# A change to a kernel

A Trainium2 kernel in Tile. Each change is traced through the code before it is run; then its result is given, and at the end why.

## The inputs

From the reference program:

~~~python
D_MODEL = 1024
BATCH = 1
SEQ = 512
DEPTH = 1
MLA_HEADS = 8
MLA_Q_RANK = 384
MLA_KV_RANK = 256
MLA_NOPE = 64
MLA_ROPE = 32
MLA_V = 64
ROPE_BASE = 10000.0
DIFF_HEADS = 4
DIFF_D = 64
IN_SPLITS = (MLA_Q_RANK, MLA_KV_RANK, MLA_ROPE,
             2 * DIFF_HEADS * DIFF_D, 2 * DIFF_HEADS * DIFF_D, DIFF_HEADS * 2 * DIFF_D)
IN_WIDTH = sum(IN_SPLITS)
IN_OFFSETS = tuple(int(v) for v in np.cumsum(IN_SPLITS)[:-1])
REL_BUCKETS = 32
REL_MAX_DIST = 128
MEM_LEN = 256
MEM_HEADS = 4
MEM_HEAD_DIM = D_MODEL // MEM_HEADS
D_FF = 2816
Q_BLOCK = 128
ALPHA = (2.0 * DEPTH) ** 0.25
BETA = (8.0 * DEPTH) ** -0.25
LN_EPS = 1e-5
RMS_EPS = 1e-6
kernel_name = "hybrid_mla_diffattn_macaron_deepnorm"
~~~

The reference program's inputs, by name, type and shape:

~~~text
x: float32 [1, 512, 1024]
mem: float32 [1, 256, 1024]
rel_bias: float32 [32, 8]
ffn1_w1: float32 [1, 1024, 2816]
ffn1_w3: float32 [1, 1024, 2816]
ffn1_w2: float32 [1, 2816, 1024]
ln1_g: float32 [1, 1024]
ln1_b: float32 [1, 1024]
w_in: float32 [1, 1024, 2208]
q_norm_g: float32 [1, 384]
kv_norm_g: float32 [1, 256]
w_q_b: float32 [1, 384, 768]
w_kv_b: float32 [1, 256, 1024]
lam_q1: float32 [1, 64]
lam_k1: float32 [1, 64]
lam_q2: float32 [1, 64]
lam_k2: float32 [1, 64]
diff_norm_g: float32 [1, 128]
w_gate: float32 [1, 1024, 2048]
b_gate: float32 [1, 2048]
w_up_mla: float32 [1, 512, 1024]
w_up_diff: float32 [1, 512, 1024]
w_o: float32 [1, 1024, 1024]
ln2_g: float32 [1, 1024]
ln2_b: float32 [1, 1024]
mem_w_q: float32 [1, 1024, 1024]
mem_w_kv: float32 [1, 1024, 2048]
mem_w_o: float32 [1, 1024, 1024]
ln3_g: float32 [1, 1024]
ln3_b: float32 [1, 1024]
ffn2_w1: float32 [1, 1024, 2816]
ffn2_w3: float32 [1, 1024, 2816]
ffn2_w2: float32 [1, 2816, 1024]
ln4_g: float32 [1, 1024]
ln4_b: float32 [1, 1024]
~~~

## The kernel

This version passes the check below. Parts that the changes do not touch are left out, as marked.

~~~python
import math
from contextlib import ExitStack
import numpy as np
import concourse.bass as bass
import concourse.tile as tile
from concourse import mybir
from concourse._compat import with_exitstack
F32 = mybir.dt.float32
F32R = mybir.dt.float32r
AF = mybir.ActivationFunctionType
ALU = mybir.AluOpType
AX = mybir.AxisListType
PSUM = bass.MemoryType.PSUM
DRAM = bass.MemoryType.DRAM
P = 128
D = 1024
S = 512
NT = S // P
KT = D // P
FF = 2816
NF = FF // P
ALPHA = 2.0 ** 0.25
LN_EPS = 1e-5
RMS_EPS = 1e-6
LAM_INIT = 0.8 - 0.6 * math.exp(0.0)
MLA_SCALE = 96.0 ** -0.5
DIFF_SCALE = 64.0 ** -0.5
MEM_SCALE = 256.0 ** -0.5
NEG = -1e30
REL = 640
SWAP = [(i + 16) % 32 for i in range(32)]
def f32(ap):
    return ap.bitcast(F32)
HOP = 150.0
class Op:
    def __init__(self, forms, outs, ins):
        self.forms, self.end = forms, None
        self.reads, self.writes = ({x.tensor.name for x in aps} for aps in (ins, outs))
class Mark:
    def __init__(self):
        self.floor, self.ops = math.inf, ()
    @property
    def at(self):
        return max([self.floor] + [math.inf if op.end is None else op.end + HOP for op in self.ops])
class Issue:
    def __init__(self):
        self.clock, self.fibers, self.count = 0.0, [], 0
        self.free, self.ready, self.pending = {}, {}, []
    def pe(self, call, out, *ins):
        for op in self.conflicts(Op((), [out], ins)):
            self.hurry(op)
        call()
        self.clock += max(math.prod(out.shape[1:]) / 2.4 + 2.5, 107.0)
        self.ready[out.tensor.name] = self.clock + 60.0
    def push(self, forms, outs, ins):
        op = Op(forms, outs, ins)
        op.deps = set(self.conflicts(op))
        self.pending.append(op)
    def conflicts(self, op):
        return [p for p in self.pending if p.writes & (op.reads | op.writes) or p.reads & op.writes]
    def best(self, op):
        data = max([0.0] + [self.ready.get(n, 0.0) + HOP for n in op.reads | op.writes])
        return min(((max(self.free.get(e, 0.0), data), e, ns, lag, call) for e, ns, lag, call in op.forms), key=lambda f: f[0] + f[2])
    def leave(self, op):
        start, engine, ns, lag, call = self.best(op)
        call()
        self.free[engine] = start + ns
        op.end = start + ns + lag
        for n in op.writes:
            self.ready[n] = op.end
        self.pending.remove(op)
        for p in self.pending:
            p.deps.discard(op)
    def hurry(self, op):
        for p in [p for p in self.pending if p in op.deps]:
            self.hurry(p)
        if op.end is None:
            self.leave(op)
    def first(self):
        return min(((self.best(op)[0], i) for i, op in enumerate(self.pending) if not op.deps), default=(math.inf, None))
    def set(self, mark, *aps):
        names = {x.tensor.name for x in aps}
        mark.ops = [op for op in self.pending if op.writes & names]
        mark.floor = max([self.clock] + [self.ready.get(n, 0.0) + HOP for n in names])
        return mark
    def when(self, *aps):
        return self.set(Mark(), *aps)
    def spawn(self, gen, rank=1, wait=None):
        self.count += 1
        self.fibers.append([rank, self.count, gen, wait])
    def run(self):
        def at(f):
            return 0.0 if f[3] is None else f[3].at if isinstance(f[3], Mark) else 0.0 if f[3]() else math.inf
        while self.fibers or self.pending:
            start, i = self.first()
            if start <= self.clock:
                self.leave(self.pending[i])
                continue
            ready = [f for f in self.fibers if at(f) <= self.clock]
            if not ready:
                self.clock = min([start] + [at(f) for f in self.fibers])
                assert self.clock < math.inf, "every generator waits"
                continue
            f = min(ready, key=lambda f: f[:2])
# ... lines 105 to 115 left out
        ns = 55.0 + n / 1.2 + 93.0 * (len(ins) + len(outs) - 2)
    elif name == "vector":
        fast = sum(math.prod(x.shape[1:]) == n for x in ins) < 2 and not any(x.space == PSUM for x in ins)
        ns = 65.0 + n * (0.55 if fast else 1.04)
    else:
        ns = 50.0 if name == "sync" else 120.0 + 80.0 * n
    return (name, ns, 1500.0 if name == "sync" else 0.0, lambda: getattr(engine, op)(*args, **kw)), outs, ins
class Timed:
    def __init__(self, issue, engine, name):
        self.issue, self.engine, self.name = issue, engine, name
    def __getattr__(self, op):
        def call(*args, **kw):
            f, outs, ins = form(self.engine, self.name, op, args, kw)
            self.issue.push([f], outs, ins)
        return call
@with_exitstack
def layer(ctx: ExitStack, tc: tile.TileContext, a: dict, out: bass.AP):
    nc = tc.nc
    const = ctx.enter_context(tc.tile_pool(name="const", bufs=1))
    wraw = ctx.enter_context(tc.tile_pool(name="wraw", bufs=3))
    wsplit = ctx.enter_context(tc.tile_pool(name="wsplit", bufs=5))
    arena = ctx.enter_context(tc.tile_pool(name="arena", bufs=20))
    ppool = ctx.enter_context(tc.tile_pool(name="ppool", bufs=2))
    work = ctx.enter_context(tc.tile_pool(name="work", bufs=6))
    tiny = ctx.enter_context(tc.tile_pool(name="tiny", bufs=12))
    psum = ctx.enter_context(tc.tile_pool(name="psum", bufs=8, space=PSUM))
    dram = ctx.enter_context(tc.tile_pool(name="dram", bufs=1, space=DRAM))
    issue = Issue()
    act, dve, pool, sp = (Timed(issue, getattr(nc, e), e) for e in ("scalar", "vector", "gpsimd", "sync"))
    def slot(name, dtype=F32R, shape=None):
        return arena.tile(shape or [P, 2, 512], dtype, tag="slot", name=name)
    def bank(name):
        return psum.tile([P, 512], F32, tag="bank", name=name)
    def wk(name, dtype=F32):
        return work.tile([P, 512], dtype, tag="wk", name=name)
    def vec(name, n=1):
        return tiny.tile([P, n], F32, tag=f"vec{n}", name=name)
    def scaled(out, src, scale=None):
        if scale is None:
            pair = [("scalar", "copy", (out, src), {}), ("vector", "tensor_copy", (out, src), {})]
        else:
            pair = [("scalar", "activation", (out, src, AF.Copy), {"scale": scale}),
                    ("vector", "tensor_scalar", (out, src, scale, None), {"op0": ALU.mult})]
        forms = [form(getattr(nc, e), e, *rest) for e, *rest in pair]
        issue.push([f[0] for f in forms], *forms[0][1:])
    def split(hi, lo, src, scale=None):
        scaled(hi, src, scale)
        if scale is None:
            dve.tensor_tensor(lo, src, f32(hi), op=ALU.subtract)
        else:
            dve.scalar_tensor_tensor(lo, src, scale, f32(hi), op0=ALU.mult, op1=ALU.subtract)
    def matmul(ps, w, x, start, stop):
        issue.pe(lambda: nc.tensor.matmul(ps, w, x, start=start, stop=stop), ps, w, x)
    def mm3(ps, w, x, first, last):
        matmul(ps, w[0], x[0], first, False)
        matmul(ps, w[0], x[1], False, False)
        matmul(ps, w[1], x[0], False, last)
    def transpose(ps, src):
        issue.pe(lambda: nc.tensor.transpose(ps, src, ident), ps, src, ident)
    def hl_of(t, *ix):
        return [t[(slice(None), i) + ix] for i in (0, 1)]
    class Weights:
        def __init__(self, depth):
            self.specs, self.tiles, self.held, self.depth = [], {}, 0, depth
        def plan(self, key, src):
            self.specs.append((key, src))
        def fetch(self):
            key, src = self.specs.pop(0)
            n = src.shape[1]
            raw = wraw.tile([P, 1024], F32, tag="raw", name=f"{key}_raw")
            sp.dma_start(raw[:, :n], src)
            hl = wsplit.tile([P, 2, 1024], F32R, tag="hl", name=f"{key}_hl")
            split(hl[:, 0, :n], hl[:, 1, :n], raw[:, :n])
            self.tiles[key] = hl
            self.held += 1
        def fill(self):
            while self.specs and self.held < self.depth:
                self.fetch()
        def take(self, key):
            while key not in self.tiles:
                self.fetch()
            return self.tiles[key]
        def done(self, key):
            del self.tiles[key]
            self.held -= 1
            self.fill()
    W = Weights(5)
    WA = Weights(3)
    ident = const.tile([P, P], F32, name="ident")
    small = const.tile([P, 22], F32, name="small")
    b_gate, g_q, g_kv, g_diff = small[:, 0:16], small[:, 16:19], small[:, 19:21], small[:, 21:22]
    half_b = const.tile([P, 16], F32, name="half_b")
    mhalf = const.tile([P, 4], F32, name="mhalf")
    mask = const.tile([P, S], F32, name="mask")
    hT = [const.tile([P, 4, 2, S], F32R, name=f"hT{i}") for i in range(2)]
    def consts():
        sp.dma_start(ident, a["ident"])
        sp.dma_start(small, a["small"])
        sp.dma_start(mask, a["mask"])
        nc.gpsimd.memset(mhalf, -0.5)
        dve.tensor_scalar(half_b, b_gate, 0.5, None, op0=ALU.mult)
    def hk(k, toks=slice(None)):
        return [hT[k // 4][:, k % 4, i, toks] for i in (0, 1)]
    def first_loads():
        w = wraw.tile([P, 1024], F32, tag="raw", name="w1_raw")
        hl = wsplit.tile([P, 2, 1024], F32R, tag="hl", name="w1_hl")
        xT = a["xT"].rearrange("(k p) t -> p k t", p=P)
        for k0, k1, x0, x1 in ((0, 2, 0, 1), (2, 4, 1, 2), (4, 8, 2, 4), (8, 8, 4, 6), (8, 8, 6, 8)):
            if k1 > k0:
                c = slice(k0 * P, k1 * P)
                sp.dma_start(w[:, c], a["ffn1_w1"][0][:, c])
            raw = slot(f"xT{x0}", F32)
            raw = raw[:, :x1 - x0]
            sp.dma_start(raw, xT[:, x0:x1])
            if k1 > k0:
                split(hl[:, 0, c], hl[:, 1, c], w[:, c])
            for k in range(x0, x1):
                split(hT[k // 4][:, k % 4, 0], hT[k // 4][:, k % 4, 1], raw[:, k - x0])
        W.specs.pop(0)
        W.tiles["w1_1_0"] = hl
        W.held = 1
    def project(name, w, toks=slice(None), o=0):
        ps = bank(name)
        for k in range(KT):
            mm3(ps, hl_of(w, slice(o + k * P, o + (k + 1) * P)), hk(k, toks), k == 0, k == KT - 1)
            if k % 2 and k < KT - 1:
                yield
        return ps
    def project_halves(name, w, ready):
        ps = bank(name)
        for half in range(2):
            yield ready[2 * half]
            yield ready[2 * half + 1]
            toks = slice(256 * half, 256 * half + 256)
            for k in range(KT):
                mm3(ps[:, toks], hl_of(w, slice(k * P, (k + 1) * P)), hk(k, toks), k == 0, k == KT - 1)
                if k % 4 == 3:
                    yield
        return ps
    h_dram = [dram.tile([S, D], F32, name=f"h_dram{i}") for i in range(3)]
    h_ready = {(n, t): Mark() for n in range(1, 4) for t in range(NT)}
    class Norm:
        def __init__(self, n):
            self.n = n
            self.g = slot(f"lng{n}", F32, [P, D])
            self.b = slot(f"lnb{n}", F32, [P, D])
            sp.dma_start(self.g, a[f"ln{n}_g"].partition_broadcast(P))
            sp.dma_start(self.b, a[f"ln{n}_b"].partition_broadcast(P))
        def __call__(self, t, acc, sums):
            n = self.n
            nmu = vec(f"nmu{n}_{t}")
            dve.tensor_scalar(nmu, sums[:, 0:1], sums[:, 1:2], -1.0 / D, op0=ALU.add, op1=ALU.mult)
            u = slot(f"u{n}_{t}", F32, [P, D])
            sq = slot(f"sq{n}_{t}", F32, [P, D])
            ssq = vec(f"ssq{n}_{t}")
            act.activation(sq, acc, AF.Square, bias=nmu, accum_out=ssq)
            dve.scalar_tensor_tensor(u, acc, nmu, self.g, op0=ALU.add, op1=ALU.mult)
            rstd = rsqrt_mean(ssq, D, LN_EPS, f"ln{n}_{t}")
            dve.scalar_tensor_tensor(acc, u, rstd, self.b, op0=ALU.mult, op1=ALU.add)
            if n == 4:
                sp.dma_start(out[t * P:(t + 1) * P], acc)
            else:
                issue.spawn(self.turn(t, acc), 0, issue.when(acc))
        def turn(self, t, acc):
            n = self.n
            for half in range(2):
                ps = bank(f"trh{n}_{t}_{half}")
                for k in range(4):
                    transpose(ps[:, k * P:(k + 1) * P], acc[:, (4 * half + k) * P:(4 * half + k + 1) * P])
                dst = hT[half][:, :, :, t * P:(t + 1) * P]
                split(dst[:, :, 0], dst[:, :, 1], ps.rearrange("p (k t) -> p k t", k=4))
            sp.dma_start(h_dram[n - 1][t * P:(t + 1) * P], acc)
            issue.set(h_ready[n, t], *hT)
            yield
    def rsqrt_mean(ssq, n, eps, name, w=1):
        ms = vec(f"ms_{name}", w)
        dve.tensor_scalar(ms, ssq, 1.0 / n, eps, op0=ALU.mult, op1=ALU.add)
        rs = vec(f"rs_{name}", w)
        pool.tensor_tensor(rs, ms, mhalf[:, :w], op=ALU.pow)
        return rs
    class Residual:
        def __init__(self, n, src):
            self.n, self.src = n, src
            self.acc = None
        def add(self, lhs, keys, first, last):
            n = self.n
            if first:
# ... lines 303 to 328 left out
    groups = [range(2 * g, 2 * g + 2) for g in range(9)] + [range(18, NF)]
    def plan_ffn(n, w1, w3, w2):
        def up(fs):
            for f in fs:
                W.plan(f"w1_{n}_{f}", w1[f])
                W.plan(f"w3_{n}_{f}", w3[f])
        up(groups[0])
        for g, fs in enumerate(groups):
            if g + 1 < len(groups):
                up(groups[g + 1])
            for f in fs:
                W.plan(f"w2_{n}_{f}", w2[f * P:(f + 1) * P])
    def ffn(n, src, ready=None):
        res = Residual(n, src)
        gT = {}
        def gated(f, pa, pb):
            s = wk(f"s{n}_{f}")
            act.activation(s, pa, AF.Silu)
            dve.scalar_tensor_tensor(s, pb, 0.5, s, op0=ALU.mult, op1=ALU.mult)
            gT[f] = slot(f"g{n}_{f}")
            split(gT[f][:, 0], gT[f][:, 1], s)
        def up(fs):
            for f in fs:
                ps = []
                for w in ("w1", "w3"):
                    key = f"{w}_{n}_{f}"
                    ps.append((yield from project(f"p{key}", W.take(key))))
                    W.done(key)
                    yield
                gated(f, *ps)
        def down(g):
            yield from res.add(lambda i, t: hl_of(gT[groups[g][i]], slice(t * P, (t + 1) * P)),
                               [f"w2_{n}_{f}" for f in groups[g]], g == 0, g == len(groups) - 1)
        if ready:
            keys = [f"w{w}_{n}_{f}" for f in groups[0] for w in (1, 3)]
            ps = [bank(f"p{key}") for key in keys]
            for part in (range(0, 3), range(3, 4)):
                for half in range(2):
                    yield ready[2 * half]
                    yield ready[2 * half + 1]
                    toks = slice(256 * half, 256 * half + 256)
                    for j in part:
                        w = W.take(keys[j])
                        for k in range(KT):
                            mm3(ps[j][:, toks], hl_of(w, slice(k * P, (k + 1) * P)), hk(k, toks), k == 0, k == KT - 1)
                        if half:
                            W.done(keys[j])
                        yield
                if part[0] == 0:
                    gated(groups[0][0], ps[0], ps[1])
            gated(groups[0][1], ps[2], ps[3])
        else:
            yield from up(groups[0])
        for g in range(len(groups)):
            if g + 1 < len(groups):
                yield from up(groups[g + 1])
            yield from down(g)
    bias_dram = dram.tile([8, P * REL], F32, name="bias_dram")
    def bias_table():
        rel = const.tile([33, 8], F32, name="rel")
        nc.vector.memset(rel[32:33], NEG)
        sp.dma_start(rel[0:32], a["rel_bias"])
        hot = arena.tile([33, REL], F32, tag="slot", name="hot")
        sp.dma_start(hot, a["onehot"])
        rows = arena.tile([8, REL], F32, tag="slot", name="rows")
        for c in range(2):
            ps = bank(f"rel{c}")
            matmul(ps[:8, :320], rel, hot[:, c * 320:(c + 1) * 320], True, True)
            dve.tensor_copy(rows[:, c * 320:(c + 1) * 320], ps[:8, :320])
        sp.dma_start(bias_dram.rearrange("h (p m) -> h p m", p=P), rows.unsqueeze(1).broadcast_to([8, P, REL]))
    neglam = const.tile([P, 1], F32, name="neglam")
    gd = const.tile([P, 1], F32, name="gd")
    def lam_calc():
        lam = const.tile([P, 4, 64], F32, name="lam")
        sp.dma_start(lam.rearrange("p a b -> p (a b)"), a["lam"].partition_broadcast(P))
        pr = const.tile([P, 2, 64], F32, name="lam_pr")
        dve.tensor_tensor(pr, lam[:, 0::2], lam[:, 1::2], op=ALU.mult)
        e = const.tile([P, 2], F32, name="lam_e")
        dve.tensor_reduce(e, pr, axis=AX.X, op=ALU.add)
        act.activation(e, e, AF.Exp)
        dve.tensor_scalar(neglam, e[:, 1:2], e[:, 0:1], -LAM_INIT, op0=ALU.subtract, op1=ALU.add)
        dve.tensor_scalar(gd, g_diff, 1.0 - LAM_INIT, None, op0=ALU.mult)
    mix = {}
    c_done, k_done, mla_scored, diff_done = Mark(), Mark(), Mark(), [Mark() for _ in range(4)]
    om_done, qk_done, vd_done = Mark(), [Mark() for _ in range(4)], Mark()
    def plan_mixer():
        W.plan("w_gm0", a["w_gate"][0])
        for k in range(0, KT, 2):
            W.plan(f"w_cq{k}", a["w_cq"][:, k * 384:(k + 2) * 384])
        for k in range(0, KT, 3):
            W.plan(f"w_ckv{k}", a["w_ckv"][:, k * 288:min(k + 3, KT) * 288])
        for j in range(1, KT):
            W.plan(f"w_gm{j}", a["w_gate"][j])
        for c in range(4):
            W.plan(f"w_vd{c}", a["w_vd"][:, c * D:(c + 1) * D])
        def qk(d):
            W.plan(f"w_qd{d}", a["w_qd"][d])
            W.plan(f"w_kd{d}", a["w_kd"][d])
        qk(0)
        for j in range(2):
            W.plan(f"w_um{j}", a["w_up_mla"][j])
        qk(1)
        for j in range(2, 4):
            W.plan(f"w_um{j}", a["w_up_mla"][j])
        qk(2)
        for j in range(2):
            W.plan(f"w_gd{j}", a["w_gate"][8 + j])
        qk(3)
        for j in range(2, KT):
            W.plan(f"w_gd{j}", a["w_gate"][8 + j])
        for j in range(4):
            W.plan(f"w_ud{j}", a["w_up_diff"][j])
        for k in range(KT):
            W.plan(f"w_o{k}", a["w_o"][k * P:(k + 1) * P])
        WA.plan("w_kn", a["w_kn"])
        for i in range(2):
            WA.plan(f"w_qr{i}", a["w_qr"][i])
            WA.plan(f"w_v{i}", a["w_kvv"][i])
            WA.plan(f"w_qn{i}", a["w_qn"][i])
    def transposed_p(pt, i, e, name):
        ps = bank(f"trp_{name}")
        for kb in range(i + 1):
            transpose(ps[:, kb * P:(kb + 1) * P], e[:, kb * P:(kb + 1) * P])
        dst = pt[:, :, i:4 * i + 1:3, :]
        split(dst[:, 0], dst[:, 1], ps[:, :(i + 1) * P].rearrange("p (k t) -> p k t", k=i + 1))
    def latents(ready):
        cn = [slot(f"cn{t}", F32, [P, 672]) for t in range(NT)]
        cT = mix["cT"] = [None] * 5
        for nm, off, width, kper, rank, norm_w in (("cq", 0, 384, 2, 384, 384), ("ckv", 384, 288, 3, 256, 256)):
            ws = [W.take(f"w_{nm}{k}") for k in range(0, KT, kper)]
            for t in range(NT):
                yield ready[t]
                ps = bank(f"{nm}{t}")
                for k in range(KT):
                    j = (k % kper) * width
                    mm3(ps[:, :width], hk(k, slice(t * P, (t + 1) * P)), hl_of(ws[k // kper], slice(j, j + width)), k == 0, k == KT - 1)
                if t == NT - 1:
                    W.depth = 3 if nm == "cq" else 2
                    for k in range(0, KT, kper):
                        W.done(f"w_{nm}{k}")
                    if nm == "ckv":
                        WA.fill()
                sq = wk(f"sq_{nm}{t}")
                ssq = vec(f"ssq_{nm}{t}")
                act.activation(sq[:, :norm_w], ps[:, :norm_w], AF.Square, accum_out=ssq)
                rs = rsqrt_mean(ssq, rank, RMS_EPS, f"{nm}{t}")
                act.activation(cn[t][:, off:off + norm_w], ps[:, :norm_w], AF.Copy, scale=rs)
                if nm == "ckv":
                    act.copy(cn[t][:, 640:672], ps[:, 256:288])
                yield
            issue.spawn(turn_latents(cn, nm), 0, issue.when(cn[NT - 1]))
    def turn_latents(cn, nm):
# ... lines 481 to 493 left out
        for j in range(3) if nm == "cq" else range(3, 5):
# ... lines 495 to 497 left out
            c = cT[j] = slot(f"cT{j}")
            g = g_q[:, j:j + 1] if j < 3 else g_kv[:, j - 3:j - 2]
            split(c[:, 0], c[:, 1], ps, scale=g)
            yield
        if nm == "ckv":
            issue.set(c_done, *cT)
    def rope(ps, rows, name):
        cos, sin = mix["cs"][:, 0], mix["cs"][:, 1]
        r, sw = wk(f"rope_r{name}"), wk(f"rope_s{name}")
        dve.tensor_tensor(r[rows], ps[rows], cos[rows], op=ALU.mult)
        dve.stream_shuffle(sw[rows], ps[rows], SWAP)
        dve.tensor_tensor(sw[rows], sw[rows], sin[rows], op=ALU.mult)
        dve.tensor_tensor(r[rows], r[rows], sw[rows], op=ALU.add)
        return r
    class Count:
        def __init__(self, n, mark=None):
            self.n, self.mark = n, mark or Mark()
        def hit(self, *aps):
            self.n -= 1
            if self.n == 0:
                issue.set(self.mark, *aps)
    def mla():
        yield c_done
        cqT, ckvT, kT = mix["cT"][:3], mix["cT"][3:], mix["kT"]
        om = mix["om"] = [None] * 4
        heads = Count(8, om_done)
        pv = [Mark() for _ in range(8)]
        wkn = WA.take("w_kn")
        for h in range(8):
            if h % 4 == 0:
                wqr = WA.take(f"w_qr{h // 4}")
                ps = bank(f"qr{h}")
                for k in range(3):
                    mm3(ps, hl_of(wqr, slice(k * P, (k + 1) * P)), hl_of(cqT[k]), k == 0, k == 2)
                WA.done(f"w_qr{h // 4}")
                r = rope(ps, slice(0, P), f"q{h}")
                qr = slot(f"qr{h}")
                split(qr[:, 0], qr[:, 1], r, scale=MLA_SCALE)
                wv = WA.take(f"w_v{h // 4}")
                vm = [slot(f"vm{h}_{j}") for j in range(2)]
                for b in range(2):
                    ps = bank(f"vm{h}_{b}")
                    for t in (2 * b, 2 * b + 1):
                        dst = ps[:, (t % 2) * 256:(t % 2) * 256 + 256]
                        for k in range(2):
                            mm3(dst, hl_of(ckvT[k], slice(t * P, (t + 1) * P)), hl_of(wv, slice(k * 256, k * 256 + 256)), k == 0, k == 1)
                    split(vm[b][:, 0], vm[b][:, 1], ps)
                WA.done(f"w_v{h // 4}")
                wqn = WA.take(f"w_qn{h // 4}")
                yield
            if h % 2 == 0:
# ... lines 549 to 556 left out
                if h % 4 == 2:
                    WA.done(f"w_qn{h // 4}")
                qT = []
                for j in range(2):
                    half = slice(64 * j, 64 * j + 64)
                    q, kt = slot(f"qT{h + j}"), kT[j]
                    split(q[0:64, 0], q[0:64, 1], psq[half], scale=MLA_SCALE)
                    split(kt[0:64, 0], kt[0:64, 1], psk[half])
                    rr = slice(32 * ((h + j) % 4), 32 * ((h + j) % 4) + 32)
                    act.copy(q[64:96, 0], f32(qr[rr, 0]))
                    dve.tensor_copy(q[64:96, 1], f32(qr[rr, 1]))
                    qT.append(q)
                    if j == 0:
                        early = issue.when(q, kt)
                yield early
            if h >= 2:
                yield pv[h - 2]
            pt = ppool.tile([P, 2, 13, P], F32R, tag="pt", name=f"ptm{h}")
            turned = Count(NT)
            for i in reversed(range(NT)):
                n = (i + 1) * P
                sc = bank(f"sm{h}_{i}")
                mm3(sc[:, :n], hl_of(qT[h % 2][0:96], slice(i * P, n)), hl_of(kT[h % 2][0:96], slice(0, n)), True, True)
                e, m, nm, ssum, rs = wk(f"e{h}_{i}"), vec(f"m{h}_{i}"), vec(f"nm{h}_{i}"), vec(f"ss{h}_{i}"), vec(f"rs{h}_{i}")
                dve.tensor_tensor_reduce(out=e[:, :n], in0=sc[:, :n], in1=mask[:, S - n:], scale=1.0, scalar=-3e38,
                                               op0=ALU.add, op1=ALU.max, accum_out=m)
                dve.tensor_scalar(nm, m, -1.0, None, op0=ALU.mult)
                act.activation(e[:, :n], e[:, :n], AF.Exp, bias=nm, accum_out=ssum)
                dve.reciprocal(rs, ssum)
                scaled(e[:, :n], e[:, :n], rs)
                def turn(i=i, e=e, pt=pt, h=h, turned=turned):
                    transposed_p(pt, i, e, f"m{h}_{i}")
                    turned.hit(pt)
                    yield
                issue.spawn(turn(), 0, issue.when(e))
                yield
            def weigh(h=h, pt=pt, vm=vm):
                ps = bank(f"om{h}")
                for kb in range(NT):
                    o = (kb % 2) * 256 + (h % 4) * 64
                    mm3(ps[:64, kb * P:], hl_of(vm[kb // 2], slice(o, o + 64)),
                        [pt[:, p, 4 * kb:4 * kb + NT - kb, :] for p in (0, 1)], kb == 0, kb == NT - 1)
                if om[h // 2] is None:
                    om[h // 2] = slot(f"om{h // 2}")
                half = slice(64 * (h % 2), 64 * (h % 2) + 64)
                split(om[h // 2][half, 0], om[h // 2][half, 1], ps[:64])
                issue.set(pv[h])
                heads.hit(om[h // 2])
                yield
            issue.spawn(weigh(), 0, turned.mark)
        WA.done("w_kn")
        issue.set(mla_scored)
        mix["pv"] = pv[6:]
    def diff():
# ... lines 611 to 613 left out
        for d in range(4):
# ... lines 615 to 621 left out
                sp.dma_start(u[:, s], bias_dram[2 * d + s, 127:127 + 639 * P].rearrange("(p m) -> p m", m=639)[:, :512])
            at = ppool.tile([P, 2, 13, P], F32R, tag="pt", name=f"ptd{d}")
            s1 = vec(f"s1_{d}", 4)
            o_ps = bank(f"od{d}")
            weighed = Count(NT)
            for i in reversed(range(NT)):
                n = (i + 1) * P
                es, s2 = [], vec(f"s2_{d}_{i}")
                for s in range(2):
                    sc = bank(f"sd{d}_{i}_{s}")
                    rows = slice(64 * s, 64 * s + 64)
                    mm3(sc[:, :n], hl_of(qd[rows], slice(i * P, n)), hl_of(kd[rows], slice(0, n)), True, True)
                    e, m, nm = wk(f"ed{d}_{i}_{s}"), vec(f"m{d}_{i}_{s}"), vec(f"nm{d}_{i}_{s}")
                    dve.tensor_tensor_reduce(out=e[:, :n], in0=sc[:, :n], in1=u[:, s, S - n:], scale=1.0, scalar=-3e38,
                                                   op0=ALU.add, op1=ALU.max, accum_out=m)
                    dve.tensor_scalar(nm, m, -1.0, None, op0=ALU.mult)
                    act.activation(e[:, :n], e[:, :n], AF.Exp, bias=nm, accum_out=s1[:, i:i + 1] if s == 0 else s2)
                    es.append(e)
                c = vec(f"c{d}_{i}")
                dve.reciprocal(c, s2)
                dve.tensor_scalar(c, c, s1[:, i:i + 1], neglam, op0=ALU.mult, op1=ALU.mult)
                dve.scalar_tensor_tensor(es[0][:, :n], es[1][:, :n], c, es[0][:, :n], op0=ALU.mult, op1=ALU.add)
                def turn(i=i, n=n, e=es[0], at=at, d=d, o_ps=o_ps, weighed=weighed):
                    transposed_p(at, i, e, f"d{d}_{i}")
                    yield issue.when(at)
                    for kb in range(i + 1):
                        mm3(o_ps[:, i * P:n], [at[:, p, 3 * kb + i] for p in (0, 1)], hl_of(vd[kb], slice(d * P, (d + 1) * P)), kb == 0, kb == i)
                    weighed.hit()
                issue.spawn(turn(), 0, issue.when(es[0]))
                yield
            def finish(d=d, s1=s1, o_ps=o_ps):
                issue.set(pv[d + 2])
                sq = wk(f"sqd{d}")
                act.activation(sq, o_ps, AF.Square)
                ssq, r1 = vec(f"ssqd{d}", 4), vec(f"r1_{d}", 4)
                dve.tensor_reduce(ssq, sq.rearrange("p (i v) -> p i v", i=NT), axis=AX.X, op=ALU.add)
                dve.reciprocal(r1, s1)
                dve.tensor_tensor(ssq, ssq, r1, op=ALU.mult)
                dve.tensor_tensor(ssq, ssq, r1, op=ALU.mult)
                rs = rsqrt_mean(ssq, P, RMS_EPS, f"od{d}", 4)
                dve.tensor_tensor(rs, rs, r1, op=ALU.mult)
                on = wk(f"on{d}")
                dve.tensor_tensor(on.rearrange("p (i v) -> p i v", i=NT), o_ps.rearrange("p (i v) -> p i v", i=NT),
                                        rs.unsqueeze(2).broadcast_to([P, NT, P]), op=ALU.mult)
                yield issue.when(on)
                ps = bank(f"trod{d}")
                for i in range(NT):
                    transpose(ps[:, i * P:(i + 1) * P], on[:, i * P:(i + 1) * P])
                o = od[d] = slot(f"odT{d}")
                split(o[:, 0], o[:, 1], ps, scale=gd)
                issue.set(diff_done[d], o)
            issue.spawn(finish(), 0, weighed.mark)
    def mixer():
        gates = {}
        def gate(b, j, ready=None):
            w = W.take(f"w_g{b}{j}")
            ps = yield from (project_halves if ready else project)(f"pg{b}{j}", w, *([ready] if ready else []))
            W.done(f"w_g{b}{j}")
            if j % 2 == 0:
                gates[b, j // 2] = slot(f"g{b}{j // 2}", F32)
            i = j if b == "m" else 8 + j
            act.activation(gates[b, j // 2][:, j % 2], ps, AF.Tanh, bias=half_b[:, i:i + 1], scale=0.5)
            yield
        def up(b, j, src):
            w = W.take(f"w_u{b}{j // 2}")
            ps = bank(f"py{b}{j}")
            for k in range(4):
                o = (j % 2) * 512 + k * P
                mm3(ps, hl_of(w, slice(o, o + P)), hl_of(src[k]), k == 0, k == 3)
            if j % 2:
                W.done(f"w_u{b}{j // 2}")
            g = gates[b, j // 2][:, j % 2]
            dve.scalar_tensor_tensor(g, g, 1.0, ps, op0=ALU.add, op1=ALU.mult)
            yield
        ready = [h_ready[1, t] for t in range(NT)]
        yield from gate("m", 0, ready)
        yield from latents(ready)
        issue.spawn(mla(), 1)
        issue.spawn(diff(), 2)
        for j in range(1, KT):
            yield from gate("m", j)
        yield mla_scored
        ws = [None] * 4
        vd = mix["vd"] = []
        W.depth = 5
        ws = [W.take(f"w_vd{c}") for c in range(4)]
        for t in range(NT):
            ps = bank(f"vd{t}")
            for k in range(KT):
                mm3(ps, hk(k, slice(t * P, (t + 1) * P)), hl_of(ws[k // 2], slice((k % 2) * 512, (k % 2) * 512 + 512)), k == 0, k == KT - 1)
                if k == 3:
                    yield
            if t == NT - 1:
                for c in range(4):
                    W.done(f"w_vd{c}")
            v = slot(f"vd{t}")
            split(v[:, 0], v[:, 1], ps)
            vd.append(v)
            yield
        issue.set(vd_done, *vd)
        def qk(d):
            pair = []
            for nm, sc in (("qd", DIFF_SCALE), ("kd", None)):
                ps = yield from project(f"{nm}{d}", W.take(f"w_{nm}{d}"))
                W.done(f"w_{nm}{d}")
                tt = slot(f"{nm}{d}")
                split(tt[:, 0], tt[:, 1], ps, scale=sc)
                pair.append(tt)
                yield
            mix["qk", d] = pair
            issue.set(qk_done[d], *pair)
# ... lines 733 to 758 left out
    def out_proj(n, w, src, xT, sizes):
        res = Residual(n, src)
        k0 = 0
        for m in sizes:
            if n == 2 and k0 + m == KT:
                load_mem()
            yield from res.add(lambda i, t: hl_of(xT[k0 + i], slice(t * P, (t + 1) * P)), [f"{w}{k}" for k in range(k0, k0 + m)], k0 == 0, k0 + m == KT)
            k0 += m
    def plan_mem():
        for j in range(KT):
            W.plan(f"mem_wk{j}", a["mem_wk"][j])
        for j in range(KT):
            W.plan(f"mem_wq{j}", a["mem_w_q"][j])
        for c in range(2):
            for q in range(4):
                W.plan(f"mem_wv{c}_{q}", a["mem_wv"][c][:, q * D:(q + 1) * D])
        for k in range(KT):
            W.plan(f"mem_w_o{k}", a["mem_w_o"][k * P:(k + 1) * P])
    mem_scored, mem_q, mem_v, mem_out = [Mark() for _ in range(2)], [Mark() for _ in range(2)], Mark(), Mark()
    def mem_heads(kk, q, vv, oT):
        outs = Count(2, mem_out)
        pv = [Mark(), Mark()]
        for hp in range(2):
            yield mem_q[hp]
            if hp:
                yield pv[0]
            pt = [ppool.tile([P, 2, 2, 512], F32R, tag="pt", name=f"ptx{hp}_{s}") for s in range(2)]
            turned = Count(NT)
            for i in range(NT):
                sc = bank(f"mx{hp}_{i}")
                for s in range(2):
                    for k in range(2):
                        mm3(sc[:, s * 256:(s + 1) * 256], hl_of(q[4 * hp + 2 * s + k], slice(i * P, (i + 1) * P)),
                            hl_of(kk[2 * hp + s], slice(k * 256, (k + 1) * 256)), k == 0, k == 1)
                nm, ss, rs = vec(f"mnm{hp}_{i}", 2), vec(f"mss{hp}_{i}", 2), vec(f"mrs{hp}_{i}", 2)
                dve.tensor_reduce(nm, sc.rearrange("p (s k) -> p s k", s=2), axis=AX.X, op=ALU.max, negate=True)
                e = wk(f"me{hp}_{i}")
                for s in range(2):
                    act.activation(e[:, s * 256:(s + 1) * 256], sc[:, s * 256:(s + 1) * 256], AF.Exp, bias=nm[:, s:s + 1], accum_out=ss[:, s:s + 1])
                dve.reciprocal(rs, ss)
                for s in range(2):
                    scaled(e[:, s * 256:(s + 1) * 256], e[:, s * 256:(s + 1) * 256], rs[:, s:s + 1])
                def turn(i=i, e=e, pt=pt, hp=hp, turned=turned):
                    ps = bank(f"trx{hp}_{i}")
                    for b in range(4):
                        transpose(ps[:, b * P:(b + 1) * P], e[:, b * P:(b + 1) * P])
                    for s in range(2):
                        dst = pt[s][:, :, :, i * P:(i + 1) * P]
                        split(dst[:, 0], dst[:, 1], ps[:, s * 256:(s + 1) * 256].rearrange("p (b t) -> p b t", b=2))
                    turned.hit(*pt)
                    yield
                issue.spawn(turn(), 0, issue.when(e))
                yield
            def weigh(pt=pt, hp=hp):
                yield mem_v
                for s in range(2):
                    for dt in range(2):
                        j = 2 * (2 * hp + s) + dt
                        ps = bank(f"mo{j}")
                        for b in range(2):
                            o = (j % 4) * P
                            mm3(ps, hl_of(vv[j // 4][b], slice(o, o + P)), [pt[s][:, p, b] for p in (0, 1)], b == 0, b == 1)
                        t = oT[j] = slot(f"moT{j}")
                        split(t[:, 0], t[:, 1], ps)
                        if j % 4 == 3:
                            issue.set(pv[hp])
                        yield
                outs.hit(oT[4 * hp + 3])
            issue.spawn(weigh(), 0, turned.mark)
    memT = []
    def load_mem():
        for p in range(4):
            m = slot(f"memT{p}")
            raw = wk(f"memT_raw{p}")
            sp.dma_start(raw.rearrange("p (k t) -> p k t", k=2), a["memT"].rearrange("(k p) t -> p k t", p=P)[:, 2 * p:2 * p + 2])
            split(m[:, 0], m[:, 1], raw)
            memT.append(m)
    def memory():
        def mk(k, toks):
            return hl_of(memT[k // 2], slice((k % 2) * 256 + toks.start, (k % 2) * 256 + toks.stop))
        kk, q, vv, oT = [], [], [[None, None], [None, None]], [None] * KT
# ... lines 840 to 879 left out
    def tables():
        early = Mark()
        early.floor = 40000.0
        yield early
        consts()
        bias_table()
        lam_calc()
    def main():
        first_loads()
        W.fill()
        issue.spawn(tables(), 8)
        yield from ffn(1, a["x"])
        yield from mixer()
        W.depth = 5
        yield from memory()
        yield from ffn(4, h_dram[2], [h_ready[3, t] for t in range(NT)])
# ... lines 896 to 901 left out
def _buckets():
    n = np.arange(511, 511 - REL, -1)
    nf = np.maximum(n, 1).astype(np.float32)
    large = 16 + (np.log(nf / np.float32(16)) / np.float32(math.log(8)) * np.float32(16)).astype(np.int32)
    b = np.where(n < 16, n, np.minimum(large, 31))
    return np.where(n < 0, 32, b)
def _constants():
    hot = (np.arange(33)[:, None] == _buckets()[None, :]).astype(np.float32)
    i = np.arange(P)
    mask = np.concatenate([np.zeros((P, S - P)), np.where(i[None, :] <= i[:, None], 0.0, NEG)], axis=1).astype(np.float32)
    inv = (np.float32(10000.0) ** (-np.arange(0, 32, 2, dtype=np.float32) / np.float32(32))).astype(np.float32)
    ang = np.arange(S).astype(np.float32)[:, None] * inv[None, :]
    cos, sin = np.cos(ang).T, np.sin(ang).T
    rope = np.stack([np.tile(np.concatenate([cos, cos]), (4, 1)), np.tile(np.concatenate([-sin, sin]), (4, 1))], axis=1)
    return {"onehot": hot, "mask": mask, "ident": np.eye(P, dtype=np.float32), "rope": rope.astype(np.float32)}
def _stationary(w):
    k, n = w.shape
    return w.reshape(k // P, P, n // P, P).transpose(2, 1, 0, 3).reshape(n // P, P, k)
def _moving(w):
    k, n = w.shape
    return w.reshape(k // P, P, n).transpose(1, 0, 2).reshape(P, -1)
# ... lines 923 to 954 left out
def kernel(**inputs):
# ... lines 956 to 959 left out
    for name, v in _layout(inputs).items():
        arrays[f"in_{name}"] = v
        args[name] = nc.dram_tensor(f"in_{name}", v.shape, mybir.dt.from_np(v.dtype), kind="ExternalInput").ap()
    out = nc.dram_tensor("out_0", (S, D), F32, kind="ExternalOutput").ap()
# ... lines 964 to 968 left out
~~~

## The check

Each version is built for the chip and then run in the instruction-level simulator with its race detector on. The run must end, and the outputs must be finite and agree with the reference within bounds. A version can fail by a data race, a semaphore race, a deadlock, NaN or inf, wrong values, a read of memory that it has not written, or a refusal by the build. The simulator fills memory that was never written with NaN and refuses most reads of bytes that still belong to an earlier tile. Tile gives a tile its slot at its first write; tiles of one tag take their slots in the order in which the code first writes them, while other ready work may be reordered; a deadlock over slots is found when the kernel is built.

## Change 1, to the kernel above

~~~diff
--- before.py
+++ after.py
@@ -1,5 +1,5 @@
 import math
-from contextlib import ExitStack
+from contextlib import ExitStack, contextmanager
 import numpy as np
 import concourse.bass as bass
 import concourse.tile as tile
@@ -31,7 +31,7 @@
 SWAP = [(i + 16) % 32 for i in range(32)]
 def f32(ap):
     return ap.bitcast(F32)
-HOP = 150.0
+HOP, SOONER, LATER = 150.0, -2000.0, 2000.0
 class Op:
     def __init__(self, forms, outs, ins):
         self.forms, self.end = forms, None
@@ -45,7 +45,7 @@
 class Issue:
     def __init__(self):
         self.clock, self.fibers, self.count = 0.0, [], 0
-        self.free, self.ready, self.pending = {}, {}, []
+        self.free, self.ready, self.pending, self.delay = {}, {}, [], 0.0
     def pe(self, call, out, *ins):
         for op in self.conflicts(Op((), [out], ins)):
             self.hurry(op)
@@ -54,12 +54,14 @@
         self.ready[out.tensor.name] = self.clock + 60.0
     def push(self, forms, outs, ins):
         op = Op(forms, outs, ins)
-        op.deps = set(self.conflicts(op))
+        op.deps, op.delay = set(self.conflicts(op)), self.delay
         self.pending.append(op)
     def conflicts(self, op):
         return [p for p in self.pending if p.writes & (op.reads | op.writes) or p.reads & op.writes]
+    def data(self, op):
+        return max([0.0] + [self.ready.get(n, 0.0) + HOP for n in op.reads | op.writes])
     def best(self, op):
-        data = max([0.0] + [self.ready.get(n, 0.0) + HOP for n in op.reads | op.writes])
+        data = self.data(op)
         return min(((max(self.free.get(e, 0.0), data), e, ns, lag, call) for e, ns, lag, call in op.forms), key=lambda f: f[0] + f[2])
     def leave(self, op):
         start, engine, ns, lag, call = self.best(op)
@@ -77,7 +79,14 @@
         if op.end is None:
             self.leave(op)
     def first(self):
-        return min(((self.best(op)[0], i) for i, op in enumerate(self.pending) if not op.deps), default=(math.inf, None))
+        free = [(self.best(op)[0], self.data(op) + op.delay, i) for i, op in enumerate(self.pending) if not op.deps]
+        start = min(free, default=(math.inf,))[0]
+        return min(((due, i, s) for s, due, i in free if s <= start + 100.0), default=(0, None, math.inf))[:0:-1]
+    @contextmanager
+    def delayed(self, ns):
+        self.delay, old = ns, self.delay
+        yield
+        self.delay = old
     def set(self, mark, *aps):
         names = {x.tensor.name for x in aps}
         mark.ops = [op for op in self.pending if op.writes & names]
@@ -185,7 +194,8 @@
             raw = wraw.tile([P, 1024], F32, tag="raw", name=f"{key}_raw")
             sp.dma_start(raw[:, :n], src)
             hl = wsplit.tile([P, 2, 1024], F32R, tag="hl", name=f"{key}_hl")
-            split(hl[:, 0, :n], hl[:, 1, :n], raw[:, :n])
+            with issue.delayed(LATER):
+                split(hl[:, 0, :n], hl[:, 1, :n], raw[:, :n])
             self.tiles[key] = hl
             self.held += 1
         def fill(self):
@@ -241,16 +251,20 @@
             if k % 2 and k < KT - 1:
                 yield
         return ps
-    def project_halves(name, w, ready):
-        ps = bank(name)
+    def project_halves(keys, ready):
+        ps = [bank(f"p{key}") for key in keys]
         for half in range(2):
             yield ready[2 * half]
             yield ready[2 * half + 1]
             toks = slice(256 * half, 256 * half + 256)
-            for k in range(KT):
-                mm3(ps[:, toks], hl_of(w, slice(k * P, (k + 1) * P)), hk(k, toks), k == 0, k == KT - 1)
-                if k % 4 == 3:
-                    yield
+            for j, key in enumerate(keys):
+                w = W.take(key)
+                for k in range(KT):
+                    mm3(ps[j][:, toks], hl_of(w, slice(k * P, (k + 1) * P)), hk(k, toks), k == 0, k == KT - 1)
+                    if k % 4 == 3:
+                        yield
+                if half:
+                    W.done(key)
         return ps
     h_dram = [dram.tile([S, D], F32, name=f"h_dram{i}") for i in range(3)]
     h_ready = {(n, t): Mark() for n in range(1, 4) for t in range(NT)}
@@ -263,6 +277,7 @@
             sp.dma_start(self.b, a[f"ln{n}_b"].partition_broadcast(P))
         def __call__(self, t, acc, sums):
             n = self.n
+            issue.delay = SOONER
             nmu = vec(f"nmu{n}_{t}")
             dve.tensor_scalar(nmu, sums[:, 0:1], sums[:, 1:2], -1.0 / D, op0=ALU.add, op1=ALU.mult)
             u = slot(f"u{n}_{t}", F32, [P, D])
@@ -272,6 +287,7 @@
             dve.scalar_tensor_tensor(u, acc, nmu, self.g, op0=ALU.add, op1=ALU.mult)
             rstd = rsqrt_mean(ssq, D, LN_EPS, f"ln{n}_{t}")
             dve.scalar_tensor_tensor(acc, u, rstd, self.b, op0=ALU.mult, op1=ALU.add)
+            issue.delay = 0.0
             if n == 4:
                 sp.dma_start(out[t * P:(t + 1) * P], acc)
             else:
@@ -361,22 +377,11 @@
                                [f"w2_{n}_{f}" for f in groups[g]], g == 0, g == len(groups) - 1)
         if ready:
             keys = [f"w{w}_{n}_{f}" for f in groups[0] for w in (1, 3)]
-            ps = [bank(f"p{key}") for key in keys]
-            for part in (range(0, 3), range(3, 4)):
-                for half in range(2):
-                    yield ready[2 * half]
-                    yield ready[2 * half + 1]
-                    toks = slice(256 * half, 256 * half + 256)
-                    for j in part:
-                        w = W.take(keys[j])
-                        for k in range(KT):
-                            mm3(ps[j][:, toks], hl_of(w, slice(k * P, (k + 1) * P)), hk(k, toks), k == 0, k == KT - 1)
-                        if half:
-                            W.done(keys[j])
-                        yield
-                if part[0] == 0:
-                    gated(groups[0][0], ps[0], ps[1])
-            gated(groups[0][1], ps[2], ps[3])
+            ps = yield from project_halves(keys[:3], ready)
+            gated(groups[0][0], ps[0], ps[1])
+            last = yield from project(f"p{keys[3]}", W.take(keys[3]))
+            W.done(keys[3])
+            gated(groups[0][1], ps[2], last)
         else:
             yield from up(groups[0])
         for g in range(len(groups)):
@@ -412,12 +417,13 @@
     c_done, k_done, mla_scored, diff_done = Mark(), Mark(), Mark(), [Mark() for _ in range(4)]
     om_done, qk_done, vd_done = Mark(), [Mark() for _ in range(4)], Mark()
     def plan_mixer():
-        W.plan("w_gm0", a["w_gate"][0])
+        for j in range(3):
+            W.plan(f"w_gm{j}", a["w_gate"][j])
         for k in range(0, KT, 2):
             W.plan(f"w_cq{k}", a["w_cq"][:, k * 384:(k + 2) * 384])
         for k in range(0, KT, 3):
             W.plan(f"w_ckv{k}", a["w_ckv"][:, k * 288:min(k + 3, KT) * 288])
-        for j in range(1, KT):
+        for j in range(3, KT):
             W.plan(f"w_gm{j}", a["w_gate"][j])
         for c in range(4):
             W.plan(f"w_vd{c}", a["w_vd"][:, c * D:(c + 1) * D])
@@ -516,6 +522,9 @@
             self.n -= 1
             if self.n == 0:
                 issue.set(self.mark, *aps)
+    live = [0]
+    def room(n):
+        return lambda: live[0] + n <= 6
     def mla():
         yield c_done
         cqT, ckvT, kT = mix["cT"][:3], mix["cT"][3:], mix["kT"]
@@ -525,6 +534,7 @@
         wkn = WA.take("w_kn")
         for h in range(8):
             if h % 4 == 0:
+                yield room(2)
                 wqr = WA.take(f"w_qr{h // 4}")
                 ps = bank(f"qr{h}")
                 for k in range(3):
@@ -574,6 +584,8 @@
             pt = ppool.tile([P, 2, 13, P], F32R, tag="pt", name=f"ptm{h}")
             turned = Count(NT)
             for i in reversed(range(NT)):
+                yield room(1)
+                live[0] += 1
                 n = (i + 1) * P
                 sc = bank(f"sm{h}_{i}")
                 mm3(sc[:, :n], hl_of(qT[h % 2][0:96], slice(i * P, n)), hl_of(kT[h % 2][0:96], slice(0, n)), True, True)
@@ -586,6 +598,7 @@
                 scaled(e[:, :n], e[:, :n], rs)
                 def turn(i=i, e=e, pt=pt, h=h, turned=turned):
                     transposed_p(pt, i, e, f"m{h}_{i}")
+                    live[0] -= 1
                     turned.hit(pt)
                     yield
                 issue.spawn(turn(), 0, issue.when(e))
@@ -625,6 +638,8 @@
             o_ps = bank(f"od{d}")
             weighed = Count(NT)
             for i in reversed(range(NT)):
+                yield room(2)
+                live[0] += 2
                 n = (i + 1) * P
                 es, s2 = [], vec(f"s2_{d}_{i}")
                 for s in range(2):
@@ -643,6 +658,7 @@
                 dve.scalar_tensor_tensor(es[0][:, :n], es[1][:, :n], c, es[0][:, :n], op0=ALU.mult, op1=ALU.add)
                 def turn(i=i, n=n, e=es[0], at=at, d=d, o_ps=o_ps, weighed=weighed):
                     transposed_p(at, i, e, f"d{d}_{i}")
+                    live[0] -= 2
                     yield issue.when(at)
                     for kb in range(i + 1):
                         mm3(o_ps[:, i * P:n], [at[:, p, 3 * kb + i] for p in (0, 1)], hl_of(vd[kb], slice(d * P, (d + 1) * P)), kb == 0, kb == i)
@@ -651,6 +667,8 @@
                 yield
             def finish(d=d, s1=s1, o_ps=o_ps):
                 issue.set(pv[d + 2])
+                yield room(2)
+                live[0] += 2
                 sq = wk(f"sqd{d}")
                 act.activation(sq, o_ps, AF.Square)
                 ssq, r1 = vec(f"ssqd{d}", 4), vec(f"r1_{d}", 4)
@@ -667,16 +685,17 @@
                 ps = bank(f"trod{d}")
                 for i in range(NT):
                     transpose(ps[:, i * P:(i + 1) * P], on[:, i * P:(i + 1) * P])
+                live[0] -= 2
                 o = od[d] = slot(f"odT{d}")
                 split(o[:, 0], o[:, 1], ps, scale=gd)
                 issue.set(diff_done[d], o)
             issue.spawn(finish(), 0, weighed.mark)
     def mixer():
         gates = {}
-        def gate(b, j, ready=None):
-            w = W.take(f"w_g{b}{j}")
-            ps = yield from (project_halves if ready else project)(f"pg{b}{j}", w, *([ready] if ready else []))
-            W.done(f"w_g{b}{j}")
+        def gate(b, j, ps=None):
+            if ps is None:
+                ps = yield from project(f"pg{b}{j}", W.take(f"w_g{b}{j}"))
+                W.done(f"w_g{b}{j}")
             if j % 2 == 0:
                 gates[b, j // 2] = slot(f"g{b}{j // 2}", F32)
             i = j if b == "m" else 8 + j
@@ -694,11 +713,13 @@
             dve.scalar_tensor_tensor(g, g, 1.0, ps, op0=ALU.add, op1=ALU.mult)
             yield
         ready = [h_ready[1, t] for t in range(NT)]
-        yield from gate("m", 0, ready)
+        early = yield from project_halves([f"w_gm{j}" for j in range(3)], ready)
+        for j, ps in enumerate(early):
+            yield from gate("m", j, ps)
         yield from latents(ready)
         issue.spawn(mla(), 1)
         issue.spawn(diff(), 2)
-        for j in range(1, KT):
+        for j in range(3, KT):
             yield from gate("m", j)
         yield mla_scored
         ws = [None] * 4
@@ -785,6 +806,8 @@
             pt = [ppool.tile([P, 2, 2, 512], F32R, tag="pt", name=f"ptx{hp}_{s}") for s in range(2)]
             turned = Count(NT)
             for i in range(NT):
+                yield room(1)
+                live[0] += 1
                 sc = bank(f"mx{hp}_{i}")
                 for s in range(2):
                     for k in range(2):
@@ -802,6 +825,7 @@
                     ps = bank(f"trx{hp}_{i}")
                     for b in range(4):
                         transpose(ps[:, b * P:(b + 1) * P], e[:, b * P:(b + 1) * P])
+                    live[0] -= 1
                     for s in range(2):
                         dst = pt[s][:, :, :, i * P:(i + 1) * P]
                         split(dst[:, 0], dst[:, 1], ps[:, s * 256:(s + 1) * 256].rearrange("p (b t) -> p b t", b=2))
~~~

### Trace

1. The hunks, in order.
- Imports, `HOP, SOONER, LATER`: names for the issue model only.
- `Issue`: each pushed op gets `delay`; `first` picks by due time among ops that start within 100 ns of the earliest; `delayed` is a context manager.
- `fetch`: the two splits into tag `hl` are pushed with `LATER`.
- `project_halves`: takes several keys and holds one PSUM bank per key.
- `Norm.__call__`: ops pushed with `SOONER`.
- `ffn`, ready branch: three keys through `project_halves`, the fourth through `project`.
- `plan_mixer`: `w_gm0..2` first, `w_gm3..7` after `w_ckv`.
- `live`/`room`: counter over tag `wk` (6 slots), used in `mla`, `diff`, `finish`, `mem_heads`.
- `gate`/`mixer`: three gates are computed from early banks, the loop starts at 3.

2. `first()`. `free` holds `(start, due, i)`, and the result is `(due, i, s)` sliced `[:0:-1]`, which gives `(s, i)`. Callers unpack `start, i`, so the order fits. With nothing free the default `(0, None, inf)` sliced gives `(inf, None)`, and `min(free, default=(math.inf,))[0]` is inf. Is `op.delay` missing on some op? The `Op((), ...)` in `pe` goes only to `conflicts`, which does not read it. All ops in `pending` come from `push`.

3. Can the returned `s` stall `run`? If the earliest start is 1000, the clock is 1000 and the pick starts at 1080, then `start <= self.clock` fails. Ready fibers run, or the clock moves to at most 1080, where the op leaves. The clock only rises, so there is no spin.

4. Does picking by due time break data order? `if not op.deps` is kept, and `deps` holds every pending op that conflicts by tile name. Directly emitted PE work still hurries its conflicts. Two conflicting accesses to one tile therefore keep their code order, and Tile derives the waits from that order.

5. Slots of tag `hl` (5) and `raw` (3) under `LATER`. Both splits of a fetch get the same +2000. Raw tiles loaded earlier are ready earlier, hence have an earlier start and due time, so ordinary picks keep fetch order. Suspicion: could a hurried split overtake an older one whose `raw` slot it needs? After `ckv`, W fetches `gm3, gm4` and then WA fetches `kn, qr0, v0`; `gm5` follows when `gm3` is done, and needs a raw slot freed by an older split. Its matmuls start only after the `gm4` projection, 24 matmuls of about 216 ns, and the older splits carry earlier dues. They normally leave well before. The hurry path is not new, but 2000 ns more slack narrows the margin. No printed line forces the bad order; this remains a small risk.

6. Weight counts. At the mixer, depth 5 holds `gm0, gm1, gm2, cq0, cq2`. In half 1 each `W.done(key)` adds one, so `cq4, cq6, ckv0` follow and 5 are held. After the last `cq` use the depth is 3: four `done` calls end with `ckv0, ckv3, ckv6`. After `ckv`, W is at 2 (`gm3, gm4`) and WA at 3, which totals 5. Takes follow the new plan order, so no `take` overruns five. In `ffn(4)` the first group is `w1_0, w3_0, w1_1, w3_1`, taken in that order.

7. PSUM in `project_halves`. Three banks are held; half 0 closes its accumulation (`k == KT - 1`) in columns 0:256 of each bank before half 1 opens in 256:512. The Trainium skill's PSUM page says `first_mm` clears bits over the whole bank, not data; the half-0 sums are complete by then, so they survive. While the three are held, `Norm.turn` needs banks for tokens 2 and 3. Five remain, and its splits release them without needing the three. The ffn branch formerly held four.

8. Are tokens ready? Half 0 waits on `ready[0]`, `ready[1]`; half 1 on 2 and 3. The fourth projection in `ffn` reads all tokens, but only after `project_halves` has returned, so all four marks have passed. `gated(groups[0][1], ps[2], last)` pairs w1_1 with w3_1, as before.

9. Gates. `gate("m", j, ps)` with a bank skips the projection; `done` was already called for that key. For j=0 and 2 the slot is made, and j=1 writes its second half. j=3 in the later loop finds `gates["m", 1]` made at j=2. Does holding that arena slot sooner overflow 20? In the latents the named holders are 4 `cn`, 5 `cT`, 2 gates and a few rope/key tiles, below 20. All four `m` gate tiles were already made by the main loop before `mla_scored`, so the later peak does not grow.

10. `room`. `run` already accepts a callable wait (`f[3]()`), and a fiber is resumed right after its test, so test and increment are not split. Pairing: `mla` +1, its `turn` -1; `diff` +2, its `turn` -2; `finish` +2, then -2 after the transposes; memory +1/-1. Nothing leaks.

11. Can holders wait on `room` in a circle? Turns release without asking for room. `finish` calls `issue.set(pv[d + 2])` before it waits, and holds nothing counted while waiting; it has rank 0, ahead of `diff` at 2. At the release point PE transposes have hurried the whole chain: `es[1]`'s last reader writes `es[0]`, so both are consumed in code. At most six counted tiles are open at any new first write.

12. Uncounted `wk` users. In `mla`, rope waits for `room(2)` without counting itself. At h=4 live is at most 4; the scores of h=4 read `q`, which comes from `qr`, which comes from `r`, so rope is emitted before new `e` tiles of that head. Diff cannot add to this: its `vd` and `qk` come after `mla_scored`. Raw loads of memory are freed by plain splits.

13. Small vectors (tag `vec1`, 12). `SOONER` may interleave the norm chains, but each `nmu`, `ssq`, `ms` ends at an op needing at most the next vector, and four tokens pass through in dependency order. Nothing printed forms a cycle.

14. Engine rules. No new instruction kind or operand appears, and GpSimd gets no PSUM operand.

15. Unseen, among others: parts of `run`, `add`, `turn_latents`, `mla`, `diff`, `mixer`, `memory`. The riskiest new behaviour is the later `hl` split against slot order, with a slot deadlock as its failure; equal delays and `held < depth` keep it in order. The forecast is that the version passes.

Verdict before the run: it passes the check (chance of passing: 79 in 100).

### Result

The version passed the check.

## Why change 1 passed

A near version deadlocked:

~~~text
DeadlockException: Deadlock detected!
Tile e1_1_3312 (needed by I-3357, InstCustomDveAnt from kernel.py::131) is waiting for a slot of tag 'wk' of pool 'work' (bufs=6); all of that tag's slots are held by e0_0_3280, e0_1_3270, e0_2_3261, e0_3_3251, e1_2_3301, e1_3_3290.
Tile w_qn1_hl_3607 (needed by I-3640, InstTensorCopy from kernel.py::131) is waiting for a slot of tag 'hl' of pool 'wsplit' (bufs=5); all of that tag's slots are held by w_gm6_hl_3228, w_gm7_hl_3443, w_kn_hl_3016, w_qr1_hl_3170, w_v1_hl_3347.
[cut]
~~~

From that version to this one (the hunks that bear on the fault; 7 others are left out):

~~~diff
--- before.py
+++ after.py
@@ -523,4 +523,7 @@
             if self.n == 0:
                 issue.set(self.mark, *aps)
+    live = [0]
+    def room(n):
+        return lambda: live[0] + n <= 6
     def mla():
         yield c_done
@@ -581,4 +585,6 @@
             turned = Count(NT)
             for i in reversed(range(NT)):
+                yield room(1)
+                live[0] += 1
                 n = (i + 1) * P
                 sc = bank(f"sm{h}_{i}")
@@ -593,4 +599,5 @@
                 def turn(i=i, e=e, pt=pt, h=h, turned=turned):
                     transposed_p(pt, i, e, f"m{h}_{i}")
+                    live[0] -= 1
                     turned.hit(pt)
                     yield
~~~

The rule comes from the code and the message: tag `wk` has six slots, and a seventh tile cannot be written until the last use of one of the six has been issued. A weak place is `mla` at heads 0 and 1. `if h >= 2: yield pv[h - 2]` holds back neither, so they can open 4 + 4 = 8 `e` tiles, while each `turn()` is emitted only once `issue.when(e)` has passed in the issue model.

The near version ran into exactly this. All four `e0_*` tiles plus `e1_3` and `e1_2` held the slots, and `e1_1`, the seventh, waited. The instruction named is an `InstCustomDveAnt`, likely the `tensor_tensor_reduce` that first writes `e`. The full cycle is cut from the message. The wait of `w_qn1_hl` for an `hl` slot is likely a consequence.

In the passing version `yield room(1)` and `live[0] += 1` precede the score, and `live[0] -= 1` comes only after `transposed_p` has issued the last reads of `e`; `pe` first hurries pending conflicting ops. A seventh counted tile is therefore written in code after a releasing read has been emitted.

The kernel before the change has no `room` and passed. Its `first` chose by start alone, without `SOONER` or `LATER`; which altered line tipped the near version was not run.

On a chip. No chip run of this version is shown, and a pass in the simulator leaves that open.

The trace in hindsight. Steps 10 and 11 decided it: the paired count and "At most six counted tiles are open at any new first write". They bound the tag that the near version exhausted, but the trace never saw that eight `e` tiles of heads 0 and 1 could be open without `room`. Its last step ranked the `hl` order as the main risk instead; the message does list an `hl` wait, beside the `wk` one.

Step 7 is false in "The ffn branch formerly held four": a slot comes at first write, and `ps[3]` was first written in the second part, so three were held while the turns of tokens 2 and 3 ran.

Steps 9 and 12 lean on left-out lines of `turn_latents`, `diff` and `memory`; step 13 is loosely argued. The pass settles the doubt of step 5 for this build.

To carry over. When issue order is changed in a kernel whose tiles are freed by separately scheduled work, count how many tiles of a tag can be first written before the first freeing read is emitted, and check that a bound such as `room` drops only after that read.
